# A change to a kernel

A Trainium2 kernel in raw Bass. Each change is traced through the code before it is run; then its result is given, and at the end why.

## The inputs

From the reference program:

~~~python
D_MODEL = 1024
BATCH = 1
SEQ = 512
DEPTH = 2
GLA_HEADS = 4
GLA_DK = 64
GLA_DV = 128
GLA_GATE_RANK = 16
GLA_GATE_TEMP = 16.0
GLA_CHUNK = 64
NSA_HEADS = 8
NSA_KV_GROUPS = 2
NSA_HPG = NSA_HEADS // NSA_KV_GROUPS
NSA_DH = 64
NSA_CMP_BLOCK = 32
NSA_CMP_STRIDE = 16
NSA_CMP_HIDDEN = 128
NSA_SEL_BLOCK = 64
NSA_TOPN = 16
NSA_WINDOW = 512
NSA_QBLOCK = 128
NSA_BRANCHES = 3
SGU_WIDTH = 2 * D_MODEL
SGU_GROUPS = 8
SGU_CHUNK = 128
FFN_HIDDEN = 4 * D_MODEL
NORM_EPS = 1e-6
NEG_BIG = -1e30
POS_BIG = 1e30
EVEN_PROJ_SIZES = (GLA_HEADS * GLA_DK, GLA_HEADS * GLA_DK, GLA_HEADS * GLA_DV, GLA_GATE_RANK, GLA_HEADS * GLA_DV, NSA_HEADS * NSA_DH, NSA_KV_GROUPS * NSA_DH, NSA_KV_GROUPS * NSA_DH, NSA_KV_GROUPS * NSA_DH, NSA_KV_GROUPS * NSA_DH, NSA_KV_GROUPS * NSA_DH, NSA_KV_GROUPS * NSA_DH, NSA_HEADS * NSA_BRANCHES)
EVEN_PROJ_WIDTH = sum(EVEN_PROJ_SIZES)
EVEN_MIX_WIDTH = GLA_HEADS * GLA_DV + NSA_HEADS * NSA_DH
DEPTH_2 = 1
HEAD_DIM = 64
N_HEADS_B = 4
def setup_inputs(seed=0):
    out = dict(first_inputs(seed))
    for name, value in second_inputs(seed + 1).items():
        if name != "x":
            out[name + "_2"] = value
    return out
def setup_inputs(seed=0):
    import zlib
    import numpy as np
    out = dict(_drawn_inputs(seed))
    spreads = {}
    factors = {'nsa_gate_b': 4.701,
     'o_ln_g': 3.8,
     'o_ln_b': 8.0,
     'b_ada_2': 6.216,
     'norm_mix_2': 8.0,
     'norm_ffn_2': 8.0,
     'norm_final_2': 2.781}
    for name, (base, spread) in spreads.items():
        noise = np.random.default_rng([zlib.crc32(name.encode()), seed]).standard_normal(out[name].shape)
        drawn = base * np.exp(spread * noise) if base else spread * noise
        out[name] = jnp.asarray(drawn.astype(out[name].dtype))
    for name, factor in factors.items():
        out[name] = (out[name] * factor).astype(out[name].dtype)
    return out
~~~

## The kernel

This version passes the check below. Parts that the changes do not touch are left out, as marked.

~~~python
from contextlib import ExitStack
import numpy as np
import concourse.bass as bass
from concourse import mybir
F32 = mybir.dt.float32
F32R = mybir.dt.float32r
I32 = mybir.dt.int32
ALU = mybir.AluOpType
ACT = mybir.ActivationFunctionType
AX = mybir.AxisListType
P = 128
SEQ, D = 512, 1024
NT = SEQ // P
DK = D // P
# ... lines 15 to 17 left out
HD = 64
# ... lines 19 to 33 left out
        self.engine, self.semaphore, self.n = engine, semaphore, 0
    def link(self, instruction):
        instruction.then_inc(self.semaphore, 1)
        self.n = self.n + 1
        self.engine.wait_ge(self.semaphore, self.n)
# ... lines 39 to 45 left out
        self.first, self.count, self.unit, self.done, self.per = first, count, unit, done, per
E_IN = ("small", "gq", "gk", "gv0", "kc", "gv1", "nq0", "nq1", "ks_kw", "vs_vw", "gr0", "gr1")
def plan():
    order = [("e_in", len(E_IN), 2), ("e_out", 4, 0),
# ... lines 50 to 54 left out
             ("s_qk", 6, 2), ("s_va", 3, 2), ("s_small", 1, 1), ("s_qkb", 2, 2), ("s_vb", 1, 2),
# ... lines 56 to 64 left out
def program(nc, A, out):
    S, N_TILES, N_UNITS = plan()
# ... lines 67 to 81 left out
    with ctx:
        def sb(name, shape, dt=F32):
            return ctx.enter_context(nc.sbuf_tensor(name, shape, dt))
        KB_ = 256
        h = sb("h", [P, NT, D])
        w_raw = sb("w_raw", [P, 2, TILE])
        w_hi = sb("w_hi", [P, 2, TILE], F32R)
        w_lo = sb("w_lo", [P, 2, TILE], F32R)
        g1_row = sb("g1_row", [P, D])
        g2_row = sb("g2_row", [P, D])
        ident = sb("ident", [P, P])
        ones = sb("ones", [P, P])
        causal = sb("causal", [P, P])
        cols = sb("cols", [P, 174])
        col_bias = sb("col_bias", [P, 2, DK])
        col_mod = sb("col_mod", [P, 4, DK])
        small = sb("small", [P, 64])
        ss = sb("ss", [P, 16])
        rstd = sb("rstd", [P, 16])
        neg_half = sb("neg_half", [P, 1])
        att_stat = sb("att_stat", [P, 2, 16])
        chunk_decay = sb("chunk_decay", [P, 2, 8])
        branch_gate = sb("branch_gate", [P, NT, NG_COLS])
        col_gain = cols[:, 0:48].rearrange("p (g k) -> p g k", g=6)
        c_col = cols[:, 48:56]
        b_ada_col = cols[:, 56:104]
        ln_g_col = cols[:, 104:120]
        ln_b_col = cols[:, 120:136]
        b_gate = cols[:, 136:138]
# ... lines 111 to 116 stand in the diff
            stack = ExitStack()
            if at_kb:
                arena[0] += 1
                stack.enter_context(nc.sbuf_tensor(f"pad{arena[0]}", [P, int(at_kb * KB_)], F32))
            t = stack.enter_context(nc.sbuf_tensor(name, shape, dt))
            stack.close()
            return t
        W_, M_, R_, E_, X_, Y_ = 0, 4, 20, 24, 34, 66
        work = place("work", [P, 2, SEQ], W_)
        const_rows = place("const_rows", [P, 2, P], W_)
# ... lines 127 to 140 left out
        v_sw = place("v_sw", [P, NT, 4, HD], Y_ + 52)
# ... lines 142 to 148 left out
        cmp_x = place("cmp_x", [P, 2, 8, 2, CMP_N], W_)
        v_cmp = place("v_cmp", [P, NT, 2, HD], W_)
        gn_sum = place("gn_sum", [P, SEQ], W_ + 2)
# ... lines 152 to 161 left out
        cmp_w2 = place("cmp_w2", [P, 2, HD], R_ + 1.5)
# ... lines 163 to 183 left out
        gate_t = place("gate_t", [P, 2 * DK, SEQ], Y_)
        bias_near = place("bias_near", [P, SLOTS, 256], Y_ + 24)
        bias_far = place("bias_far", [P, 2, SLOTS, 224], Y_ + 28)
        q_kb = place("q_kb", [P, 4, SEQ], Y_ + 36)
        f_tmp = place("f_tmp", [P, SEQ], Y_ + 44)
# ... lines 189 to 194 stand in the diff
        yt_lo = place("yt_lo", [P, 4, SEQ], Y_ + 56, F32R)
        mg_hi = place("mg_hi", [P, DK, SEQ], X_, F32R)
        mg_lo = place("mg_lo", [P, DK, SEQ], X_ + 16, F32R)
        col_no = place("col_no", [P, 260], Y_ + 48, I32)
# ... lines 199 to 202 left out
        ps = ctx.enter_context(nc.psum_tensor("ps", [P, 8, 512], F32))
# ... lines 204 to 234 left out
        f_made, f_sum, up_ready = sem("f_made"), sem("f_sum"), sem("up_ready")
        a_scored, a_maxed, a_exped, a_turned, a_copied, a_valued, a_normed, a_rowed, a_taken = (sem(x) for x in (
            "a_scored", "a_maxed", "a_exped", "a_turned", "a_copied", "a_valued", "a_normed", "a_rowed", "a_taken"))
        mg_ready, upa_gated = sem("mg_ready"), sem("upa_gated")
        far_turned, far_ready = sem("far_turned"), sem("far_ready")
# ... lines 240 to 279 left out
        DENSE_E = 2 * E_IN.index("gr0")
# ... lines 281 to 290 left out
        S_UNITS = [(dil_, it, t, half) for dil_ in (True, False) for it in range(2) for t in range(NT) for half in range(2)]
        N_S = len(S_UNITS)
        class Filler:
            def __init__(self):
                self.units = []
                for name, kind in (("s_small", "small"), ("s_qkb", "turned"), ("s_vb", "straight"), ("s_gate", "turned"),
# ... lines 297 to 302 left out
                self.first = S["s_small"].unit
                before, after = DK, (4, 4)
                n = len(self.steps) - before - sum(after)
                self.bounds = [0, before] + [before + n * (u + 1) // N_S for u in range(N_S)]
# ... lines 307 to 331 left out
        def _(sp):
# ... lines 333 to 411 left out
            n = S["s_small"].first
# ... lines 413 to 430 left out
        def _(pool):
            chain = Chain(pool, pool_chain)
            nc.gpsimd.memset(ident[:, :], 0.0).then_inc(pool_chain, 1)
# ... lines 434 to 440 left out
            chain.link(nc.gpsimd.affine_select(out=ident[:, :], in_=ident[:, :], compare_op=ALU.not_equal, fill=1.0,
# ... lines 442 to 444 left out
            nc.gpsimd.memset(ones[:, :], 1.0).then_inc(consts_made, 1)
            n_squares = [0]
            def rstds(count):
                for _ in range(count):
# ... lines 449 to 452 left out
                    chain.link(nc.gpsimd.tensor_scalar(ss[:, c:c + 1], ss[:, c:c + 1], EPS, None, ALU.add))
# ... lines 454 to 465 left out
            nc.gpsimd.tensor_tensor(w_lo[:, 1, :], w_raw[:, 1, :], w_hi[:, 1, :].bitcast(F32),
                                    ALU.subtract).then_inc(w_lo_ready, 1)
# ... lines 468 to 475 left out
            for hd in range(GLA_HEADS):
                pool.wait_ge(bank_free, 4 + DENSE_E + hd + 1)
                pool.wait_ge(gn_done, hd + 1)
                nc.gpsimd.tensor_tensor(o_gla[:, hd, :], o_gla[:, hd, :], e_t[:, 4 + hd, :], ALU.mult).then_inc(gla_value, 1)
# ... lines 480 to 494 left out
            def ada_use(cc, k):
# ... lines 496 to 502 left out
                add = nc.gpsimd.tensor_tensor(ada_acc[:, cc % 2, :], ada_acc[:, cc % 2, :], ada_w[:, s, :], ALU.add)
# ... lines 504 to 524 left out
            nc.gpsimd.iota(col_no[:, 0:256], pattern=[[1, 256]], base=0, channel_multiplier=0).then_inc(f_made, 1)
            nc.gpsimd.iota(col_no[:, 256:257], pattern=[[0, 1]], base=0, channel_multiplier=1).then_inc(f_made, 1)
            for f in range(DK):
                pool.wait_ge(bank_free, 4 + S["s_upb"].unit + f + 1)
                nc.gpsimd.tensor_tensor(gate_of(f), gate_of(f), gate_of(DK + f),
                                        ALU.add).then_inc(y_value, 1)
# ... lines 531 to 533 left out
        def _(act):
# ... lines 535 to 725 left out
            def in_between(x):
# ... lines 727 to 752 left out
                if x == 16:
                    act.wait_ge(gla_oe, 8)
                    for hd in range(GLA_HEADS):
                        o = nc.scalar.activation(gn_square[:, hd, :], o_gla[:, hd, :], ACT.Square)
# ... lines 757 to 790 left out
            def gla_high(hd):
                act.wait_ge(gla_value, hd + 1)
                nc.scalar.activation(gla_hi[:, hd, :], o_gla[:, hd, :], ACT.Copy).then_inc(gla_hi_ready, 1)
# ... lines 794 to 898 left out
            for i in range(6):
                if i:
                    split_next(st, i, 0, i // 2)
                for f in range(2):
# ... lines 903 to 911 left out
                    nc.scalar.activation(dst, src, ACT.Copy, scale=HD ** -0.5 if u < 6 else 1.0).then_inc(bank_free, 1)
# ... lines 913 to 921 left out
            def keep_far(x):
                st = S["s_va"]
                act.wait_ge(mm_done, st.done + 2 + x + 1)
                if x >= 2:
                    act.wait_ge(far_turned, x - 1)
# ... lines 927 to 929 left out
            def take_far(x):
                act.wait_ge(far_turned, x + 1)
                nc.scalar.activation(v_ab[:, :, 256 + P * x:256 + P * (x + 1)],
                                     ps[:, 4 + x, :].rearrange("p (r c) -> p r c", r=4), ACT.Copy).then_inc(far_ready, 1)
# ... lines 934 to 937 left out
            take_far(0)
            keep_far(2)
            take_far(1)
            keep_far(3)
            def exp_scores(u):
                s = u % 2
                dil_, it, t, half = S_UNITS[u]
                a, b = (256 - P * min(2, t + 1), SEQ) if dil_ else (0, P * (t + 1))
                st_ = att_stat[:, s, 8 * (u // 2 % 2):8 * (u // 2 % 2) + 8]
                act.wait_ge(a_maxed, u + 1)
                if u >= 2:
                    act.wait_ge(a_turned, u - 1)
                nc.scalar.activation(s_prob[:, s, a:b], ps[:, s, a:b], ACT.Exp, scale=-1.0, bias=st_[:, 1:2],
                                     accum_out=st_[:, 2:3]).then_inc(a_exped, 1)
# ... lines 952 to 959 left out
            def take_filled(j):
# ... lines 961 to 963 left out
                if kind == "small":
                    fa = f_row[0:4, :]
                    nc.scalar.activation(fa, src[0:4, :], ACT.Identity, bias=b_forget[:, 0:1])
# ... lines 967 to 970 left out
                elif name == "s_qkb":
                    nc.scalar.activation(q_kb[:, 2 * i + f, :], src, ACT.Copy,
                                         scale=HD ** -0.5 if i == 0 else 1.0).then_inc(bank_free, 1)
                elif kind == "straight":
                    nc.scalar.activation(v_ab[:, 2 * f:2 * f + 2, 768:1024], src.rearrange("p (t c) -> p t c", t=2),
                                         ACT.Copy).then_inc(bank_free, 1)
                elif name == "s_gate":
                    nc.scalar.activation(gate_of(2 * i + f), src, ACT.Tanh, scale=0.5).then_inc(bank_free, 1)
# ... lines 979 to 991 stand in the diff
                copy_turned(u)
                if u + 2 < N_S:
                    exp_scores(u + 2)
            for phase in range(N_S, N_S + 3):
# ... lines 996 to 1031 left out
        def _(dve):
            chain = Chain(dve, dve_chain)
            def split_lo(n, slot):
                dve.wait_ge(w_hi_ready, n + 1)
                nc.vector.tensor_tensor(w_lo[:, slot, :], w_raw[:, slot, :], w_hi[:, slot, :].bitcast(F32),
                                        ALU.subtract).then_inc(w_lo_ready, 1)
            def split_next(st, i, q):
                if isinstance(i, int) and st.first + i + 1 >= N_TILES:
                    return
                split_lo(i + (st.first + 1), (st.first + q + 1) % 2)
# ... lines 1042 to 1051 left out
            def first_lo():
                for k in range(DK):
                    dve.wait_ge(x_hi_ready, k + 1)
                    nc.vector.scalar_tensor_tensor(x_lo[:, k, :], ps[:, k, :], col_gain[:, 0, k:k + 1],
                                                   x_hi[:, k, :].bitcast(F32), ALU.mult, ALU.subtract).then_inc(x_ready, 1)
            def turned_lo(p, a):
                for k in range(DK):
                    hi, dst = x_hi[:, k, 256 * a:256 * a + 256], x_lo[:, k, 256 * a:256 * a + 256]
                    dve.wait_ge(x_hi_ready, x_base(p, a) + k + 1)
                    if p >= 4:
                        o = nc.vector.tensor_tensor(dst, work[:, k % 2, 0:256], hi.bitcast(F32), ALU.subtract)
                    else:
                        o = nc.vector.scalar_tensor_tensor(dst, turned_piece(p, a, k), col_gain[:, p, k:k + 1],
                                                           hi.bitcast(F32), ALU.mult, ALU.subtract)
                    o.then_inc(x_ready, 1)
            def split_counted(n):
                dve.wait_ge(w_lo_ready, n)
                split_lo(n, n % 2)
# ... lines 1070 to 1073 left out
            def post(pass_no, e, partial, row_no, p):
                n = S[HEADS[p]].first
                dve.wait_ge(rows_loaded, 16 * row_no)
                for a in range(2):
# ... lines 1078 to 1080 left out
                    for t in (2 * a, 2 * a + 1):
# ... lines 1082 to 1086 left out
                        nc.vector.scalar_tensor_tensor(h[:, t, :], m[:, t, :], rstd[:, c:c + 1], h[:, t, :],
                                                       ALU.mult, ALU.add).then_inc(h_ready, 1)
# ... lines 1089 to 1095 left out
            def add_sum(pass_no, t):
                dve.wait_ge(mm_done, sum_done(pass_no, t))
                nc.vector.tensor_tensor(m[:, t, :], m[:, t, :], bank_pair(t), ALU.add).then_inc(m_added, 1)
# ... lines 1099 to 1105 left out
            split_lo(0, 0)
            first_lo()
            def gate_sums():
                dve.wait_ge(e_masks, 1)
                for b_ in range(2):
                    dve.wait_ge(gla_pre, b_ + 1)
                    chain.link(nc.vector.tensor_scalar(cum[:, b_, :], cum[:, b_, :], 0.0, None, ALU.min))
                    chain.link(nc.vector.tensor_tensor(cum[:, b_, :], cum[:, b_, :], t1[:, b_, :], ALU.subtract))
                    chain.link(nc.vector.tensor_scalar(cum[:, b_, :], cum[:, b_, :], 1.0 / 16.0, None, ALU.mult))
                    chain.link(nc.vector.tensor_tensor_scan(cum[:, b_, :], keep[:, :], cum[:, b_, :], 0.0,
                                                            ALU.mult, ALU.add))
                    c3 = cum[:, b_, :].rearrange("p (n c) -> p n c", c=CH)
                    nc.vector.tensor_tensor(k_end[:, b_, :].rearrange("p (n c) -> p n c", c=CH),
                                            c3[:, :, CH - 1:CH].broadcast_to([P, 8, CH]), c3,
                                            ALU.subtract).then_inc(gla_log, 1)
# ... lines 1121 to 1127 left out
            def cmp_blocks(step):
# ... lines 1129 to 1131 left out
                for g in range(2):
                    src = x_c[:, 2 * x + g, :].rearrange("p (c s) -> p s c", s=CMP_STRIDE)
                    o = nc.vector.tensor_tensor(
                        cmp_x[:, step % 2, :, g, :], src[:, 0:CMP_STRIDE:2, part:part + CMP_N],
                        cmp_pos[:, x, 8 * part:8 * part + 8].unsqueeze(2).broadcast_to([P, 8, CMP_N]), ALU.add)
# ... lines 1137 to 1145 left out
            def next_states(v):
                b_, t = divmod(v, 4)
                dve.wait_ge(gla_ds, v + 1)
                for c in range(2 if t < 3 else 1):
                    n = 2 * t + c
                    chain.link(nc.vector.scalar_tensor_tensor(
                        state[:, b_, n + 1, :], state[:, b_, n, :], chunk_decay[:, b_, n:n + 1],
                        ps[:, 5 + c, 0:P], ALU.mult, ALU.add))
                dve.sem_inc(gla_s, 1)
            def cmp_max(w):
# ... lines 1156 to 1158 left out
                add = nc.vector.tensor_tensor(
                    part, ps[:, 7, :].rearrange("p (t h c) -> p h t c", h=4, t=NT),
                    cmp_add[:, :, :].unsqueeze(1).broadcast_to([P, 4, NT, 32]), ALU.add)
                chain.link(add)
                flat = part.rearrange("p h t c -> p (h t) c")
                chain.link(nc.vector.tensor_reduce(stat, flat, AX.X, ALU.max))
                nc.vector.tensor_tensor(flat, flat, stat.unsqueeze(2).broadcast_to([P, 16, 32]),
                                        ALU.subtract).then_inc(cmp_less, 1)
            def cmp_scale(w):
# ... lines 1168 to 1171 left out
                chain.link(nc.vector.tensor_tensor(part, part, cmp_one[:, :, :].unsqueeze(1).broadcast_to([P, 4, NT, 32]),
                                                   ALU.mult))
                chain.link(nc.vector.tensor_reduce(stat, flat, AX.X, ALU.add))
# ... lines 1175 to 1180 left out
                nc.vector.tensor_tensor(flat, flat, stat.unsqueeze(2).broadcast_to([P, 16, 32]),
                                        ALU.mult).then_inc(cmp_ready, 1)
            def gn_scale(hd):
                dve.wait_ge(gn_spread, hd + 1)
                nc.vector.scalar_tensor_tensor(o_gla[:, hd, :], o_gla[:, hd, :], gla_norm[:, hd:hd + 1], ps[:, 3 + hd, :],
                                               ALU.mult, ALU.mult).then_inc(gn_done, 1)
            def in_between(x):
                if x == 2:
                    gate_sums()
                if x == 3:
                    dve.wait_ge(e_loaded, 16 * 3)
                    dve.wait_ge(bank_free, 4 + 3)
                    nc.vector.tensor_tensor(branch_gate[:, :, :], branch_gate[:, :, :],
                                            gate_rows[:, :].unsqueeze(1).broadcast_to([P, NT, NG_COLS]),
                                            ALU.add).then_inc(gates_added, 1)
# ... lines 1196 to 1222 left out
                if x == 19:
                    for hd in range(GLA_HEADS):
                        gn_scale(hd)
            for x in range(DENSE_E):
                if x % 2 == 0 and x:
                    n = x // 2 + 1
                    split_lo(n, n % 2)
# ... lines 1230 to 1232 left out
            def n_max(u, z):
# ... lines 1234 to 1237 left out
                nc.vector.tensor_tensor_reduce(
                    out=scores, in0=scores, in1=n_causal[:, SEQ - nk:SEQ], scale=-1.0, scalar=3.0e38,
                    op0=ALU.add, op1=ALU.min, accum_out=n_stat(u)[:, z:z + 1]).then_inc(n_maxed, 1)
            def n_scale(u):
                it, t, half = N_UNITS_E[u]
                hd, nk, st_ = 2 * it + half, P * (t + 1), n_stat(u)
                dve.wait_ge(n_exped, 2 * u + 2)
                chain.link(nc.vector.reciprocal(st_[:, 4:6], st_[:, 2:4]))
                for z in range(2):
                    part = n_prob[:, u % 2, z, 0:nk]
                    nc.vector.tensor_scalar(part, part, st_[:, 4 + z:5 + z], branch_gate[:, t, 3 * hd + 1 + z:3 * hd + 2 + z],
                                            ALU.mult, ALU.mult).then_inc(n_scaled, 1)
            def n_take(pair):
# ... lines 1251 to 1255 left out
                nc.vector.tensor_tensor(lo, src, hi.bitcast(F32), ALU.subtract).then_inc(n_taken, 1)
            def gate_r(x):
                hd = x - DENSE_E
                if hd == 0:
                    dve.wait_ge(bank_free, 4 + DENSE_E)
                dve.wait_ge(r_tanh, hd + 1)
                nc.vector.scalar_tensor_tensor(e_t[:, 4 + hd, :], e_t[:, 4 + hd, :], 1.0, ps[:, 7, :],
                                               ALU.add, ALU.mult).then_inc(bank_free, 1)
            def gla_part(hd):
                dve.wait_ge(gla_hi_ready, hd + 1)
                nc.vector.tensor_tensor(gla_lo[:, hd, :], o_gla[:, hd, :], gla_hi[:, hd, :].bitcast(F32),
                                        ALU.subtract).then_inc(gla_ready, 1)
            def split_lo_part(n, part):
                dve.wait_ge(w_hi_ready, n + 1)
                c = slice(part * TILE // 2, (part + 1) * TILE // 2)
                o = nc.vector.tensor_tensor(w_lo[:, n % 2, c], w_raw[:, n % 2, c], w_hi[:, n % 2, c].bitcast(F32), ALU.subtract)
# ... lines 1272 to 1296 left out
            split_lo(len(E_IN) + 1, (len(E_IN) + 1) % 2)
# ... lines 1298 to 1302 left out
            def two_parts(hi, lo, src):
                chain.link(nc.vector.tensor_copy(hi, src))
                return nc.vector.tensor_tensor(lo, src, hi.bitcast(F32), ALU.subtract)
# ... lines 1306 to 1322 left out
            def ada_take(cc):
                dve.wait_ge(ada_mm, cc + 1)
                if cc in (2, 5):
                    row_ = g1_row if cc == 2 else g2_row
                    nc.vector.tensor_tensor(row_[:, :], row_[:, :], bank_pair(3), ALU.add).then_inc(ada_mod, 1)
                    return
                j = {0: 0, 1: 1, 3: 2, 4: 3}[cc]
                chain.link(nc.vector.tensor_tensor(col_mod[:, j, :], ps[:, 6, 0:DK], b_ada_col[:, DK * cc:DK * cc + DK],
                                                   ALU.add))
                if j % 2 == 0:
                    nc.vector.tensor_copy(col_bias[:, j // 2, :], col_mod[:, j, :]).then_inc(ada_mod, 1)
                else:
                    p = 4 + j // 2
                    nc.vector.scalar_tensor_tensor(col_gain[:, p, :], col_mod[:, j, :], 1.0, col_gain[:, p, :],
                                                   ALU.add, ALU.mult).then_inc(ada_mod, 1)
# ... lines 1338 to 1358 left out
            def y_part(f):
                dve.wait_ge(y_hi_ready, f + 1)
                nc.vector.tensor_tensor(y_lo[:, :, f * P:(f + 1) * P], work[:, f % 2, :].rearrange("p (n c) -> p n c", c=P),
                                        y_hi[:, f, :].bitcast(F32).rearrange("p (n c) -> p n c", c=P),
                                        ALU.subtract).then_inc(y_ready, 1)
            def gated(f):
# ... lines 1365 to 1367 left out
                chain.link(nc.vector.scalar_tensor_tensor(r, w_sum[:, f // 2, :], ln_b_col[:, f:f + 1],
                                                          b_s_row[:, f // 2, :], ALU.mult, ALU.add))
                dve.wait_ge(mix_mm, f + 1)
                w4 = work[:, f % 2, :].rearrange("p (n c) -> p n c", c=P)
                nc.vector.scalar_tensor_tensor(w4, ps[:, 4 + f % 4, :].rearrange("p (n c) -> p n c", c=P),
                                               ln_g_col[:, f:f + 1], r.unsqueeze(1).broadcast_to([P, NT, P]),
                                               ALU.mult, ALU.add).then_inc(mix_evac, 1)
# ... lines 1375 to 1382 left out
            for i in range(st.count):
                split_next(st, i, i)
                if i == 0:
# ... lines 1386 to 1388 left out
                    for t in range(NT):
                        dve.wait_ge(ln_rstd, t + 1)
                        nc.vector.tensor_scalar(v_ln[:, t, :], v_ln[:, t, :], mv[:, t, 0:1], mv[:, t, 1:2],
                                                ALU.subtract, ALU.mult).then_inc(ln_done, 1)
# ... lines 1393 to 1403 left out
            dve.wait_ge(f_made, 2)
# ... lines 1405 to 1408 left out
            chain.link(nc.vector.tensor_scalar(near_0, part_i, 4.0, part_r, ALU.mult, ALU.add))
            chain.link(nc.vector.tensor_scalar(near_0, near_0, float(P), None, ALU.add))
            chain.link(nc.vector.tensor_scalar(far_0, part_i, 96.0, None, ALU.add))
            for which, base in ((0, near_0), (1, far_0)):
                chain.link(nc.vector.tensor_scalar(dist[:, which, :], col_f[:, 0:256], -1.0, base, ALU.mult, ALU.add))
                chain.link(nc.vector.tensor_scalar(bad[:, which, :], dist[:, which, :], 0.0, NEG, ALU.is_lt, ALU.mult))
            chain.link(nc.vector.tensor_scalar(bad[:, 2, :], dist[:, 0, :], float(DILATED[0][0]), NEG, ALU.is_gt, ALU.mult))
            chain.link(nc.vector.tensor_tensor(bad[:, 0, :], bad[:, 0, :], bad[:, 2, :], ALU.add))
# ... lines 1417 to 1420 left out
            chain.link(nc.vector.tensor_tensor(bad[:, 2, :], bad[:, 2, :], bad[:, 1, :], ALU.add))
            for slot in range(SLOTS):
                nc.vector.scalar_tensor_tensor(bias_near[:, slot, :], dist[:, 0, :], -ALIBI[slot],
                                               bad[:, 0, :], ALU.mult, ALU.add)
                for g in range(2):
                    nc.vector.scalar_tensor_tensor(bias_far[:, g, slot, :], dist[:, 1, 0:224],
                                                   -4.0 * ALIBI[(g + 1) * SLOTS + slot],
                                                   bad[:, 1 + g, 0:224], ALU.mult, ALU.add)
            nc.vector.memset(causal_row[:, 0:SEQ - P], 0.0)
            chain.link(nc.vector.tensor_copy(causal_row[:, SEQ - P:SEQ], causal[:, :]))
            for i in range(2, 6):
# ... lines 1432 to 1439 stand in the diff
                s = u % 2
                dil_, it, t, half = S_UNITS[u]
                st_ = stat(u)
                dve.wait_ge(a_scored, u + 1)
                if not dil_:
                    n = P * (t + 1)
                    nc.vector.tensor_tensor_reduce(
                        out=ps[:, s, 0:n], in0=ps[:, s, 0:n], in1=causal_row[:, SEQ - n:SEQ], scale=-1.0,
                        scalar=3.0e38, op0=ALU.add, op1=ALU.min, accum_out=st_[:, 1:2]).then_inc(a_maxed, 1)
# ... lines 1449 to 1451 left out
                chain.link(nc.vector.tensor_tensor_reduce(
                    out=near, in0=near, in1=bias_near[:, slot, 256 - n0:256], scale=-1.0,
                    scalar=3.0e38, op0=ALU.add, op1=ALU.min, accum_out=st_[:, 0:1]))
                far = ps[:, s, 256:512].rearrange("p (g c) -> p g c", g=2)
                nc.vector.tensor_tensor_reduce(
                    out=far, in0=far, in1=bias_far[:, :, slot, 96 - 32 * t:224 - 32 * t], scale=-1.0,
                    scalar=st_[:, 0:1], op0=ALU.add, op1=ALU.min, accum_out=st_[:, 1:2]).then_inc(a_maxed, 1)
            def norm_rows(u):
# ... lines 1460 to 1464 left out
                nc.vector.tensor_scalar(o_rows[:, pair % 2, half * HD:(half + 1) * HD], ps[:, 4 + half, 0:HD],
                                        st_[:, 3:4], 0.5, ALU.mult, ALU.mult).then_inc(a_normed, 1)
            def take_pair(pair):
# ... lines 1468 to 1474 left out
                chain.link(nc.vector.tensor_copy(hi, src))
                nc.vector.tensor_tensor(lo, src, hi.bitcast(F32), ALU.subtract).then_inc(a_taken, 1)
            def forget_sum():
                dve.wait_ge(f_sum, 1)
# ... lines 1479 to 1486 stand in the diff
                        split_lo(filler.tile(j) + 2, filler.tile(j) % 2)
            def take_up(phase):
                for j in filler.finished(phase):
                    name, kind, i, f = filler.units[j]
                    if name == "s_upa":
                        dve.wait_ge(mm_done, filler.done(j))
                        nc.vector.scalar_tensor_tensor(gate_of(f), gate_of(f), 1.0, ps[:, 6 + j % 2, :],
# ... lines 1494 to 1499 stand in the diff
                if u % 2 == 0 and u >= 2:
                    take_pair(u // 2 - 1)
                take_up(u + 1)
                norm_rows(u)
                if u == 3:
                    forget_sum()
                split_filled(u)
            split_filled(N_S)
# ... lines 1508 to 1516 stand in the diff
                nc.vector.tensor_tensor(mg_lo[:, f, :], gate_of(f), mg_hi[:, f, :].bitcast(F32),
                                        ALU.subtract).then_inc(mg_ready, 1)
            for f in range(DK):
# ... lines 1520 to 1529 stand in the diff
                for t in (2 * a, 2 * a + 1):
                    dve.wait_ge(mm_done, sum_done(8, t))
                    chain.link(nc.vector.tensor_tensor(m[:, t, :], bank_pair(t), g1_row[:, :], ALU.mult))
                    nc.vector.tensor_tensor(h[:, t, :], h[:, t, :], m[:, t, :], ALU.add).then_inc(h_ready, 1)
# ... lines 1534 to 1567 left out
            for t in range(NT):
                split_next(S["g_down1"], t, t)
                chain.link(nc.vector.tensor_tensor(m[:, t, :], m[:, t, :], g2_row[:, :], ALU.mult))
                chain.link(nc.vector.tensor_tensor(h[:, t, :], h[:, t, :], m[:, t, :], ALU.add))
            dve.wait_ge(rows_loaded, 16 * 5)
            for a in range(2):
                for t in (2 * a, 2 * a + 1):
                    dve.wait_ge(mm_done, sum_done(10, t))
                    chain.link(nc.vector.tensor_tensor(m[:, t, :], bank_pair(t), g2_row[:, :], ALU.mult))
                    nc.vector.tensor_tensor(h[:, t, :], h[:, t, :], m[:, t, :], ALU.add).then_inc(h_ready, 1)
# ... lines 1578 to 1583 left out
        def _(pe):
# ... lines 1585 to 1588 left out
            def first_transposes():
                for t in range(NT):
                    pe.wait_ge(xs_ready, t + 1)
                    for k in range(DK):
                        o = nc.tensor.transpose(ps[:, k, t * P:(t + 1) * P], m[:, t, k * P:(k + 1) * P], ident[:, :])
                        if t == NT - 1:
                            o.then_inc(xt_done, 1)
            def transposed(p, t):
                pe.wait_ge(xs_ready, 4 * p + t + 1)
                for k in range(DK):
                    c = (t % 2) * P
                    o = nc.tensor.transpose(turned_piece(p, t // 2, k)[:, c:c + P], m[:, t, k * P:(k + 1) * P], ident[:, :])
# ... lines 1601 to 1733 left out
            for which, count in ((0, 120), (1, 54)):
                nc.tensor.transpose(ps[:, which, 0:count], const_rows[0:count, which, :],
                                    ident[0:count, 0:count]).then_inc(consts_turned, 1)
            pe.wait_ge(consts_taken, 2)
            first_transposes()
            def dense(x, middle):
# ... lines 1740 to 1745 left out
                if name == "small" and f == 1:
                    pe.wait_ge(bank_free, 4 + 1)
                    for t in range(NT):
                        o = nc.tensor.transpose(ps[:, bank_, t * 32:(t + 1) * 32], f_row[96:128, t * P:(t + 1) * P],
                                                ident[96:128, 96:128])
# ... lines 1751 to 1768 left out
            def gate_scores():
                pe.wait_ge(e_loaded, 16 * 3)
                pe.wait_ge(bank_free, 4 + 1)
                for b_ in range(2):
                    nc.tensor.matmul(ps[:, 6 + b_, :], w_gate[HD:HD + RANK, b_ * P:(b_ + 1) * P], f_row[HD:HD + RANK, :],
# ... lines 1774 to 1785 left out
            def cmp_keys():
                pe.wait_ge(cmp_act, 1)
                for g in range(2):
                    for half in range(2):
                        nc.tensor.matmul(ps[half * HD:(half + 1) * HD, 7, 128 + 32 * g:160 + 32 * g], cmp_w2[:, 0, :],
                                         cmp_hid[:, g, :], start=True, stop=True)
                for t in range(NT):
                    for g in range(2):
                        o = nc.tensor.matmul(ps[32 * t:32 * t + 32, 7, 192 + HD * g:192 + HD * (g + 1)], cmp_hid[:, 2 + g, :],
# ... lines 1795 to 1820 left out
            def scores_gla(v):
# ... lines 1822 to 1831 left out
                nc.tensor.transpose(ps[:, 3, P:2 * P], k_end[:, b_, toks], ident[:, :]).then_inc(gla_a, 1)
            def ds_gla(v):
# ... lines 1834 to 1841 left out
                for c in range(2):
                    r = slice(c * CH, (c + 1) * CH)
                    for j in range(2):
                        hd = 2 * b_ + j
                        o = nc.tensor.matmul(ps[j * HD:(j + 1) * HD, 5 + c, 0:P],
                                             k_end_t[r, v % 2, j * HD:(j + 1) * HD], g_v[r, t, hd * P:(hd + 1) * P],
                                             start=True, stop=True)
                o.then_inc(gla_ds, 1)
            def o_gla_of(v):
# ... lines 1851 to 1856 left out
                for j in range(2):
                    hd = 2 * b_ + j
                    nc.tensor.matmul(ps[:, 3 + j, 3 * P:4 * P], g_v[:, t, hd * P:(hd + 1) * P], am[:, v % 2, j, :],
                                     start=True, stop=False)
                for c in range(2):
                    for j in range(2):
                        r = slice(j * HD, (j + 1) * HD)
# ... lines 1864 to 1866 left out
            def gn_sums():
                pe.wait_ge(gn_sq, 1)
                pe.wait_ge(gla_ket, 8)
                for hd in range(GLA_HEADS):
                    o = nc.tensor.matmul(ps[32 * hd:32 * hd + 32, 4, :], ones[:, 0:32], gn_square[:, hd, :], start=True, stop=True)
                o.then_inc(gn_mm, 1)
            def gn_spreads():
                pe.wait_ge(gn_rs, 1)
                for hd in range(GLA_HEADS):
                    nc.tensor.matmul(ps[:, 3 + hd, :], ident[:, 32 * hd:32 * hd + 1].broadcast_to([P, P]), gn_sum[:, :],
# ... lines 1877 to 1906 left out
            def n_scores(u):
                it, t, half = N_UNITS_E[u]
                hd, g, nk, toks = 2 * it + half, it // 2, P * (t + 1), slice(t * P, (t + 1) * P)
# ... lines 1910 to 1913 left out
                for z in range(2):
                    r = slice(z * HD, (z + 1) * HD)
                    nc.tensor.matmul(ps[:, 2 * (u % 2) + z, 0:nk], nq_t[r, hd, toks], k_sw[r, g, 0:nk],
                                     start=True, stop=True).then_inc(n_scored, 1)
            def n_turn(u, z):
# ... lines 1919 to 1924 left out
                for i in range(t + 1):
                    o = nc.tensor.transpose(ps[:, 4 + 2 * z, i * P:(i + 1) * P], n_prob[:, u % 2, z, i * P:(i + 1) * P], ident[:, :])
                o.then_inc(n_turned, 1)
            def n_values(part):
# ... lines 1929 to 1934 left out
                for i in range(t + 1):
                    for half in range(2):
                        o = nc.tensor.matmul(ps[half * HD:(half + 1) * HD, 5, 0:P], v_sw[:, i, 2 * z + g, :],
                                             n_prob_t[(2 * pair + half) % 3][:, z, i * P:(i + 1) * P],
                                             start=(z == 0 and i == 0), stop=False)
                for half in range(2 * z):
                    o = nc.tensor.matmul(ps[half * HD:(half + 1) * HD, 5, 0:P], v_cmp[:, t, g, :], cmp_pt[:, 2 * it + half, :],
# ... lines 1942 to 1994 left out
            def ada(cc):
                pe.wait_ge(ada_sum, cc + 1)
                if cc in (2, 5):
                    for half in range(2):
                        o = nc.tensor.matmul(ps[:, 6 + half, :], ones[:, :], ada_acc[:, cc % 2, half * 512:(half + 1) * 512],
                                             start=True, stop=True)
                else:
                    for k in range(DK):
                        o = nc.tensor.matmul(ps[:, 6, k:k + 1], ada_acc[:, cc % 2, k * P:(k + 1) * P], ones[:, 0:1],
# ... lines 2004 to 2043 left out
            for i in range(1, st.count):
                straight_tile(st, i, i)
                if i == 1:
                    pe.wait_ge(x_ready, x_base(3, 0))
                    pe.wait_ge(s_masks, 1)
                    for g in range(8):
                        o = nc.tensor.transpose(ps[:, 4 + g // 4, (g % 4) * P:(g % 4 + 1) * P], w_s[:, g, :], ident[:, :])
                        if g % 4 == 3:
                            o.then_inc(ws_mm, 1)
                if i == 3:
                    for half in range(2):
                        pe.wait_ge(ws_copied, half + 1)
                        nc.tensor.matmul(ps[:, 6 + half, :], ones[:, :],
# ... lines 2057 to 2080 left out
            def far_turn(x):
                pe.wait_ge(bank_free, 4 + S["s_va"].unit + 2 + x + 1)
                for c in range(4):
                    o = nc.tensor.transpose(ps[:, 4 + x, c * P:(c + 1) * P], s_prob[:, x % 2, c * P:(c + 1) * P], ident[:, :])
                o.then_inc(far_turned, 1)
# ... lines 2086 to 2092 left out
            def s_scores(u):
                s = u % 2
                dil_, it, t, half = S_UNITS[u]
                r, toks = slice(half * HD, (half + 1) * HD), slice(t * P, (t + 1) * P)
                if u >= 2:
                    pe.wait_ge(a_exped, u - 1)
                if u == 16:
                    pe.wait_ge(f_made, 3)
# ... lines 2101 to 2107 stand in the diff
                nc.tensor.matmul(ps[:, s, 256 - n0:256], q_k[r, it, toks],
                                 q_k[r, 6 + it, P * (t + 1) - n0:P * (t + 1)], start=True, stop=True)
                for g in (1, 2):
                    for c in range(4):
                        o = nc.tensor.matmul(ps[32 * c:32 * c + 32, s, 128 * g + 128:128 * g + 256],
# ... lines 2113 to 2115 left out
            def s_turn(u):
# ... lines 2117 to 2123 left out
                for i in range(n):
                    o = nc.tensor.transpose(ps[:, 2 + s, i * P:(i + 1) * P],
                                            s_prob[:, s, first + i * P:first + (i + 1) * P], ident[:, :])
                o.then_inc(a_turned, 1)
            def s_values(u):
                s, pair = u % 2, u // 2
                dil_, it, t, half = S_UNITS[u]
                v = it * P + half * HD
# ... lines 2132 to 2136 left out
                if not dil_:
                    for i in range(t + 1):
                        o = nc.tensor.matmul(ps[:, 4 + half, 0:HD], s_prob_t[:, s, i * P:(i + 1) * P],
                                             v_ab[:, i, 768 + v:768 + v + HD], start=(i == 0), stop=(i == t))
# ... lines 2141 to 2143 left out
                for i in range(n0):
                    nc.tensor.matmul(ps[:, 4 + half, 0:HD], s_prob_t[:, s, i * P:(i + 1) * P],
                                     v_ab[:, t + 1 - n0 + i, v:v + HD], start=(i == 0), stop=False)
                for g in (1, 2):
                    for c in range(4):
                        lhs = s_prob_t[:, s, (n0 + g - 1) * P + 32 * c:(n0 + g - 1) * P + 32 * c + 32]
                        o = nc.tensor.matmul(ps[32 * c:32 * c + 32, 4 + half, 0:HD], lhs,
                                             v_ab[:, c, 256 * g + v:256 * g + v + HD], start=False, stop=(g == 2))
                o.then_inc(a_valued, 1)
            def s_rows(pair):
# ... lines 2154 to 2156 left out
                nc.tensor.transpose(ps[:, 5, P:2 * P], o_rows[:, pair % 2, :], ident[:, :]).then_inc(a_rowed, 1)
            def fill(j, k):
# ... lines 2159 to 2161 left out
                if k == 0:
                    pe.wait_ge(w_lo_ready, n + 1)
                    if kind == "up" and f >= 2:
                        pe.wait_ge(upa_gated, f - 1)
# ... lines 2166 to 2168 left out
                if kind == "up":
                    if f == 0 and k == 0:
                        pe.wait_ge(a_taken, N_S // 4)
# ... lines 2172 to 2182 left out
                            k == 0, k == DK - 1)
                if k == filler.depth(j) - 1:
                    o.then_inc(mm_done, 1)
            pe.wait_ge(bank_free, 4 + S["s_va"].unit + 4)
            s_scores(0)
# ... lines 2188 to 2196 stand in the diff
                    s_scores(u + 2)
                if u % 2 == 0 and u >= 2:
                    s_rows(u // 2 - 1)
                for j, k in filler.during(u + 1):
                    fill(j, k)
                s_values(u)
            for j, k in filler.during(N_S + 1):
                fill(j, k)
            s_rows(N_S // 2 - 1)
            for j, k in filler.during(N_S + 2):
                fill(j, k)
            pe.wait_ge(a_taken, N_S // 2)
# ... lines 2209 to 2248 left out
~~~

## The check

Each version is built for the chip and then run in the instruction-level simulator with its race detector on. The run must end, and the outputs must be finite and agree with the reference within bounds. A version can fail by a data race, a semaphore race, a deadlock, NaN or inf, wrong values, a read of memory that it has not written, or a refusal by the build. The simulator fills memory that was never written with NaN and refuses most reads of bytes that still belong to an earlier tile.

## Change 1, to the kernel above

~~~diff
--- before.py
+++ after.py
@@ -111,6 +111,7 @@
         gla_norm = cols[:, 138:142]
         cmp_pos = cols[:, 142:174].rearrange("p (x a) -> p x a", x=2)
         b_forget = sb("b_forget", [4, 1])
+        f_pick = sb("f_pick", [P, 4], F32R)
         f_row = sb("f_row", [P, SEQ])
         arena = [0]
         def place(name, shape, at_kb, dt=F32):
@@ -189,6 +190,7 @@
         o_rows = place("o_rows", [P, 2, P], Y_ + 46)
         v_ab = place("v_ab", [P, NT, 1024], M_)
         causal_row = place("causal_row", [P, SEQ], W_)
+        f_two = place("f_two", [P, SEQ], W_ + 2, F32R)
         s_prob = place("s_prob", [P, 2, SEQ], E_)
         s_prob_t = place("s_prob_t", [P, 2, SEQ], R_)
         yt_hi = place("yt_hi", [P, 4, SEQ], Y_ + 48, F32R)
@@ -979,13 +981,13 @@
                 if filler.closes(j):
                     n = filler.tile(j) + 2
                     split_hi(n, n % 2, loaded(n), filler.done(j))
+            take_far(2)
+            take_far(3)
+            exp_scores(0)
+            act.wait_ge(far_turned, 4)
+            exp_scores(1)
             n = S["s_small"].first + 1
             split_hi(n, n % 2, loaded(n), S["s_va"].done + 6)
-            take_far(2)
-            exp_scores(0)
-            take_far(3)
-            act.wait_ge(far_turned, 4)
-            exp_scores(1)
             for u in range(N_S):
                 for j in filler.finished(u):
                     take_filled(j)
@@ -1432,8 +1434,6 @@
                 split_next(S["s_qk"], i, i % 2)
             for i in range(3):
                 split_next(S["s_va"], i, i % 2)
-            n = S["s_small"].first + 1
-            split_lo(n, n % 2)
             def stat(u):
                 return att_stat[:, u % 2, 8 * (u // 2 % 2):8 * (u // 2 % 2) + 8]
             def max_scores(u):
@@ -1479,8 +1479,12 @@
                 fa, fb = f_row[0:4, :], f_tmp[0:4, :]
                 chain.link(nc.vector.tensor_scalar(fa, fa, 0.0, None, ALU.min))
                 chain.link(nc.vector.tensor_tensor(fb, fb, fa, ALU.subtract))
-                nc.vector.tensor_tensor_scan(fa, ones[0:4, 0:1].broadcast_to([4, SEQ]), fb, 0.0,
-                                             ALU.mult, ALU.add).then_inc(f_made, 1)
+                chain.link(nc.vector.tensor_tensor_scan(fa, ones[0:4, 0:1].broadcast_to([4, SEQ]), fb, 0.0,
+                                                        ALU.mult, ALU.add))
+                nc.vector.tensor_tensor(f_pick[:, :], ident[:, 0:4], ident[:, 32:36], ALU.add)
+                chain.link(nc.vector.tensor_scalar(f_two[:, :], causal_row[:, :], 0.0, None, ALU.mult))
+                chain.link(nc.vector.tensor_copy(f_two[0:4, :], fa))
+                nc.vector.tensor_tensor(f_two[32:36, :], fa, f_two[0:4, :].bitcast(F32), ALU.subtract).then_inc(f_made, 1)
             def split_filled(phase):
                 for j in filler.finished(phase):
                     if filler.closes(j):
@@ -1494,6 +1498,8 @@
                                                        ALU.add, ALU.mult).then_inc(upa_gated, 1)
             max_scores(0)
             max_scores(1)
+            n = S["s_small"].first + 1
+            split_lo(n, n % 2)
             for u in range(N_S):
                 if u + 2 < N_S:
                     max_scores(u + 2)
@@ -1508,9 +1514,10 @@
             take_up(N_S + 1)
             take_pair(N_S // 2 - 1)
             take_up(N_S + 2)
-            split_filled(N_S + 2)
+            dve.wait_ge(upa_gated, DK)
             dve.wait_ge(bank_free, 4 + S["s_upa"].unit)
             dve.sem_inc(bank_free, DK)
+            split_filled(N_S + 2)
             st = S["s_upb"]
             def mg_part(f):
                 dve.wait_ge(y_hi_ready, 16 + f + 1)
@@ -1520,10 +1527,10 @@
                 dve.wait_ge(mm_done, st.done + f + 1)
                 nc.vector.scalar_tensor_tensor(gate_of(DK + f), gate_of(DK + f), 1.0,
                                                ps[:, (st.unit + f) % 4, :], ALU.add, ALU.mult).then_inc(bank_free, 1)
-                if f >= 2:
+                if f in (2, 3):
                     mg_part(f - 2)
-            mg_part(DK - 2)
-            mg_part(DK - 1)
+            for f in range(2, DK):
+                mg_part(f)
             splits_halved("s_out")
             n = S["g_up0"].first
             for a in range(2):
@@ -2101,7 +2108,7 @@
                 if not dil_:
                     n, hd = P * (t + 1), 2 * it + half
                     nc.tensor.matmul(ps[:, s, 0:n], q_kb[r, it, toks], q_kb[r, 2 + it, 0:n], start=True, stop=False)
-                    nc.tensor.matmul(ps[:, s, 0:n], ident[0:4, hd:hd + 1].broadcast_to([4, P]), f_row[0:4, 0:n],
+                    nc.tensor.matmul(ps[:, s, 0:n], f_pick[:, hd:hd + 1].broadcast_to([P, P]), f_two[:, 0:n],
                                      start=False, stop=True).then_inc(a_scored, 1)
                     return
                 n0 = P * min(2, t + 1)
@@ -2188,9 +2195,10 @@
             far_turn(3)
             pe.wait_ge(bank_free, 4 + S["s_small"].unit)
             s_scores(1)
-            pe.wait_ge(far_ready, 4)
+            pe.wait_ge(far_ready, 3)
             for j, k in filler.during(0):
                 fill(j, k)
+            pe.wait_ge(far_ready, 4)
             for u in range(N_S):
                 s_turn(u)
                 if u + 2 < N_S:
~~~

### Trace

1. The hunks in order.
 - New persistent `f_pick` [P,4] F32R, 16 bytes per partition, before `f_row` and the arena.
 - New arena tensor `f_two` [P,SEQ] F32R at `W_ + 2`.
 - ACT: order of `take_far(2)`, `take_far(3)`, `exp_scores(0)`, `exp_scores(1)` and `split_hi(n)`, with n = s_small.first+1.
 - DVE: `split_lo(n, n % 2)` goes from before `def stat` to after `max_scores(1)`.
 - DVE `forget_sum`: scan linked; `f_pick` and `f_two` written; the `f_made` increment moves to the last write.
 - DVE tail: new wait on `upa_gated`; `split_filled(N_S + 2)` moves behind the `bank_free` increment.
 - DVE: `mg_part(2..7)` all run after the upb loop.
 - PE `s_scores`: the bias matmul contracts 128 rows of `f_pick` and `f_two`.
 - PE: `far_ready` 3 before `during(0)`, 4 after it.

2. Space. TILE is in a left-out line; a tile of two 128-column units over DK = 8 gives 8·256 = 2048 elements.
 `h` and the three weight buffers: 4·16384 = 65536. Rows g1, g2: 8192, giving 73728. ident, ones, causal: 1536, giving 75264. cols 696, col_bias 64, col_mod 128, small 256, ss 64, rstd 64, neg_half 4, att_stat 128, chunk_decay 64: 76732. branch_gate with 24 columns: 384, giving 77116. b_forget 4 and f_row 2048: 79168.
 The highest printed arena end is `yt_lo` at 66+56 KiB plus 8 KiB, 130 KiB = 133120. The sum is 212288. The Trainium skill's SBUF page gives about 208 KiB usable, about 212,800. Some 500 bytes remain before rounding, and `f_pick` takes 16, or 32 if rounded. Left-out placements could end higher, but the printed ones fit.

3. `f_two` placement. `causal_row` is 512·4 = 2048 bytes at W_, so it fills 0..2 KiB. `f_two` fills 2..4 KiB, and `M_` (`v_ab`) starts at 4. Does `f_two` overlap a live tensor? `work[:, 1, :]` has the same bytes. Its printed users are the SGU gating and `turned_lo` with p = 4 before this phase, and `turned_lo` with p = 5 afterwards. `causal_row` already replaces `work[:, 0, :]` in the same window. `gn_sum`, `cmp_x` and `v_cmp` belong to the earlier mixer. The homes of `dist`, `bad` and `col_f` are left out; `dist` and `bad` are last read while making the biases on DVE, before `forget_sum`. No printed collision.

4. `forget_sum`, at u == 3. `fa` is `f_row[0:4]`, scanned, then waited through the chain. `f_pick[:, c] = ident[:, c] + ident[:, 32+c]`: row c and row 32+c hold 1, all others 0. Both inputs start at partition 0, the same quadrant.
 `f_two = causal_row * 0.0` over all 128 rows and 512 columns. `causal_row` was written fully: columns 0..383 by memset, 384..511 by the linked copy. Could 0 times the mask be NaN? Only for an infinite or NaN mask; NEG_BIG is -1e30 and gives -0. The mask's making is left out, but `ALU.add` of it feeds scores and a max.
 Then rows 0..3 take the rounded `fa`, linked, and rows 32..35 take `fa - hi`. Inputs of that last operation both start at partition 0; the output starts at 32, a quadrant boundary. Each read of freshly written bytes follows a linked write: zero fill, then copy, then subtract.

5. Is `f_pick` ordered with PE? Its write carries no increment. Three later DVE instructions follow, and the last increments `f_made`. The Trainium skill's TensorE page calls DVE a strict FIFO; the Vector page's warning concerns a next operation that reads a preceding one's tail before it has landed. Here two chain waits and two further completed operations stand between, and the Vector page says an intervening DVE operation removes the stale read. The consumer waits `f_made` >= 3: Pool gives two from the iotas and `dve.wait_ge(f_made, 2)` precedes the bias work, so the third can only be DVE's. This closes, though less directly than an own increment would.

6. The bias matmul, u = 16 (it 0, t 0, half 0): n = 128, hd = 0. It adds sum over p of f_pick[p,0]·f_two[p,col] = hi + lo of row 0, which is `fa[0]`. For u = 31: it 1, t 3, half 1, hd = 3, n = 512; rows 3 and 35. Both operands are F32R and were written through F32R outputs, as `w_hi` and `w_lo` are. Does a single-pass format lose precision? The residual row repairs the rounding of row 0..3, and the picks are exact ones. The unselected rows are zeros in `f_pick` and finite in `f_two`. The first matmul keeps start=True and the second start=False on the same bank, columns 0..n, so accumulation is as before. `f_row` is no longer read by this matmul.

7. ACT reorder against PE and DVE. PE issues `s_scores(0)`, `far_turn(3)`, the wait on s_small.unit, then `s_scores(1)`. `far_turn(3)` needs the bank freed by `keep_far(3)`, which ACT issued before the moved block. So `take_far(2)` and `take_far(3)` proceed without DVE. `exp_scores(0)` waits a_maxed 1; DVE now reaches `max_scores(0)` without needing `w_hi_ready` of tile n. `max_scores(1)` needs a_scored 2, and `s_scores(1)` waits only for banks freed by ACT's copies. Then ACT runs `split_hi(n)` and DVE `split_lo(n)`. Had `split_lo` stayed before `max_scores(0)`, a cycle would exist: exp 0 behind max 0 behind split. Both moved, so it does not.
 `exp_scores(0)` overwrites `s_prob[:, 0]`, last read by `far_turn(2)`: `take_far(2)` waited far_turned 3. `exp_scores(1)` writes slot 1, after the wait for 4.

8. Weight order. PE's `during(0)` uses tile s_small.first, split by `split_next(S["s_va"], 2, ...)`. It does not use tile n. Tile n's slot was last read by the last s_va tile, and `split_hi` waits s_va.done + 6. DVE's `split_filled(0)` comes later, in the loop, so the counts stay in tile order.

9. `far_ready` 3 before `during(0)`. ACT increments 1, 2, 3, 4 in order; 3 means bank 6 (x = 2) has been read. `bounds` starts `[0, before]` with before = DK = 8, so `during(0)` is eight steps, the one s_small unit. The fill bank is `6 + j % 2`, so j = 0 is bank 6. Bank 7 belongs to `take_far(3)` and first comes with j = 1, after the wait for 4. Banks 4 and 5 and the `v_ab` far columns are used by `s_values`, also after 4. No bank conflict.

10. DVE tail. `upa_gated` gets one per s_upa unit from `take_up`, all on DVE, the last at phase N_S + 2. `sem_inc(bank_free, DK)` stands for those units, so their number is DK = 8 and the new wait is met. The `bank_free` wait needs only units before upa, taken by ACT. `split_filled(N_S + 2)` then waits on `w_hi_ready` from ACT's split, which waits for filler matmuls already done. An earlier `bank_free` does not let PE read an unsplit tile if its `w_lo_ready` wait holds; the upb PE loop is left out.

11. `mg_part`. f = 2, 3 in the loop give parts 0, 1; `range(2, DK)` gives 2..7. All eight occur once, in order. Each waits `y_hi_ready` 16+f+1, from ACT's copy after Pool's add, which waits for `bank_free` 4 + upb.unit + f + 1. The upb loop no longer waits for parts 2..5, so DVE depends on less inside it. `mg_lo` at 50..66 KiB lies below `gate_t` at 66. `mg_ready` still reaches its total before `splits_halved("s_out")`.

12. Weighing. No printed line yields a fault. The riskiest new access is PE's full-height read of `f_two` and `f_pick`; the full-width zero fill, the linked writes and `f_made` >= 3 close it. The early fill is closed by its bank being 6. Residual doubt is the narrow space margin, the left-out arena users of `W_ + 2`, and the unlinked `f_pick` write. The forecast is that the version passes.

Verdict before the run: it passes the check (chance of passing: 84 in 100).

### Result

The version passed the check. It also gave the right result on a Trainium2 chip.

## Why change 1 passed

A near version failed with a data race:

~~~text
PsumBankConflict: PSUM bank conflict (core 0): PE WRITE(ps) and the earlier PE WRITE(ps) both use PSUM bank 1, partitions 0-31, and nothing orders them: the earlier instruction is PE instruction #7892 and engine PE is only synchronized with PE instructions through #7856. PSUM collision: two Tensor Engine matmuls from different row tiles (stationary operands at SBUF partitions 64 and 0, tiling mode 64x128) write the same PSUM bank quadrant (partitions 0-127 and 0-127) without ordering. The PE array runs different row tiles of one tiling mode concurrently; on trn2 this is NRT error 1004 (PSUM_COLLISION) at 4 or more fp32 columns per matmul and silently wrong sums at 1-2 columns.
[cut]
~~~

From that version to this one:

~~~diff
--- before.py
+++ after.py
@@ -1482,6 +1482,6 @@
                 chain.link(nc.vector.tensor_tensor_scan(fa, ones[0:4, 0:1].broadcast_to([4, SEQ]), fb, 0.0,
                                                         ALU.mult, ALU.add))
-                nc.vector.tensor_tensor(f_pick[0:HD, :], ident[0:HD, 0:4], ident[0:HD, 32:36], ALU.add)
-                chain.link(nc.vector.tensor_scalar(f_two[0:HD, :], causal_row[0:HD, :], 0.0, None, ALU.mult))
+                nc.vector.tensor_tensor(f_pick[:, :], ident[:, 0:4], ident[:, 32:36], ALU.add)
+                chain.link(nc.vector.tensor_scalar(f_two[:, :], causal_row[:, :], 0.0, None, ALU.mult))
                 chain.link(nc.vector.tensor_copy(f_two[0:4, :], fa))
                 nc.vector.tensor_tensor(f_two[32:36, :], fa, f_two[0:4, :].bitcast(F32), ALU.subtract).then_inc(f_made, 1)
@@ -2109,5 +2109,5 @@
                     n, hd = P * (t + 1), 2 * it + half
                     nc.tensor.matmul(ps[:, s, 0:n], q_kb[r, it, toks], q_kb[r, 2 + it, 0:n], start=True, stop=False)
-                    nc.tensor.matmul(ps[:, s, 0:n], f_pick[0:HD, hd:hd + 1].broadcast_to([HD, P]), f_two[0:HD, 0:n],
+                    nc.tensor.matmul(ps[:, s, 0:n], f_pick[:, hd:hd + 1].broadcast_to([P, P]), f_two[:, 0:n],
                                      start=False, stop=True).then_inc(a_scored, 1)
                     return
~~~

The place most easily broken is the pair of accumulating matmuls in `s_scores`. For half = 1 the first reads `q_kb[r, ...]` with `r` at partitions 64 to 127, 64 rows high. The near version's second matmul read `f_pick[0:HD, ...]` and `f_two[0:HD, 0:n]`, also 64 rows high but starting at partition 0. Both write `ps[:, s, 0:n]` with no wait between. The message reports this shape: stationary operands at 64 and 0, mode 64x128, bank 1, which is s = 1 and so an odd u with half = 1. The exact pair is likely the two matmuls of one such call, since the message gives no source line.

The passing version reads all 128 rows: `f_pick[:, hd:hd + 1].broadcast_to([P, P])` and `f_two[:, 0:n]`. That matmul fills the array's height, so the two are not row tiles of one tiling mode. The full-height fills in `forget_sum` make the extra rows finite zeros.

The rule that row tiles of one tiling mode must not write one bank quadrant unordered comes from the message and the PSUM skill page. In the kernel before the change the bias matmul was 4 rows high at partition 0; its protection was likely a different tiling mode from the 64-row one. The chip run of the passing version was right; the near version on the chip is not run.

The trace in hindsight. The decisive risk was missed, however: step 6 compares start flags, bank and columns, but never the row heights and start partitions of the two matmuls, which is where the near version fails. Steps 4 and 6 do establish what the full height needs, zeros in every unselected row of `f_pick` and rows c and 32+c picked, and step 12 names the full-height read as riskiest, but for its contents only. Step 2 rests on assumed `TILE` and `NG_COLS` values, step 3 on left-out arena users, steps 8 to 10 partly on left-out filler and PE lines, including the fill bank. The pass settles the doubts about space, `W_ + 2` and the unlinked `f_pick` write for the check.

To carry over. When a change alters how many rows a TensorE matmul contracts, compare its tiling mode and start partition with the neighbouring unordered matmuls into the same PSUM bank quadrant: different starts in one tiling mode are row tiles and collide.
